# A change to a kernel

A Trainium2 kernel in raw Bass. Each change is traced through the code before it is run; then its result is given, and at the end why.

## The inputs

From the reference program:

~~~python
D_MODEL = 2048
BATCH = 1
SEQ = 256
DEPTH = 2
EXPAND = 2
W_MIX = EXPAND * D_MODEL
W_CONV = W_MIX // 2
CONV_GROUPS = 16
CONV_WIDTH = 3
N_RET_HEADS = 8
W_RET = W_MIX - W_CONV
RET_DV = W_RET // N_RET_HEADS
RET_DK = RET_DV // 2
W_QK = N_RET_HEADS * RET_DK
RET_CHUNK = 128
ROPE_THETA = 10000.0
NORM_EPS = 1e-6
W_IN_SPLITS = (W_CONV, W_CONV, W_CONV, W_CONV, W_QK, W_QK, W_RET, W_RET)
W_IN_TOTAL = sum(W_IN_SPLITS)
kernel_name = "hybrid_shortconv_retention_parallel_heads"
_drawn_inputs = setup_inputs
def setup_inputs(seed: int = 0) -> dict:
    key = jax.random.key(seed)
    ks = jax.random.split(key, 12)
    f32 = jnp.float32
    x = jax.random.normal(ks[0], (BATCH, SEQ, D_MODEL), f32)
    c = jax.random.normal(ks[1], (BATCH, D_MODEL), f32)
    offset = jax.random.randint(ks[2], (BATCH, 1), 0, 1024, dtype=jnp.int32)
    positions = jnp.arange(SEQ, dtype=jnp.int32)[None, :] + offset
    norm_pre = 1.0 + 0.05 * jax.random.normal(ks[3], (DEPTH, D_MODEL), f32)
    norm_post = 1.0 + 0.05 * jax.random.normal(ks[4], (DEPTH, D_MODEL), f32)
    w_ada = 0.1 * D_MODEL ** -0.5 * jax.random.normal(ks[5], (DEPTH, D_MODEL, 3 * D_MODEL), f32)
    b_ada = 0.01 * jax.random.normal(ks[6], (DEPTH, 3 * D_MODEL), f32)
    w_in = D_MODEL ** -0.5 * jax.random.normal(ks[7], (DEPTH, D_MODEL, W_IN_TOTAL), f32)
    conv_w = CONV_WIDTH ** -0.5 * jax.random.normal(ks[8], (DEPTH, CONV_WIDTH, W_CONV), f32)
    gn_gain = 1.0 + 0.05 * jax.random.normal(ks[9], (DEPTH, W_RET), f32)
    w_out = W_MIX ** -0.5 * jax.random.normal(ks[10], (DEPTH, W_MIX, D_MODEL), f32)
    return {"x": x, "c": c, "positions": positions, "norm_pre": norm_pre, "norm_post": norm_post,
            "w_ada": w_ada, "b_ada": b_ada, "w_in": w_in, "conv_w": conv_w,
            "gn_gain": gn_gain, "w_out": w_out}
def setup_inputs(seed=0):
    import zlib
    import numpy as np
    out = dict(_drawn_inputs(seed))
    spreads = {}
    factors = {'norm_pre': 6.423, 'norm_post': 8.0, 'b_ada': 3.971, 'gn_gain': 200.0}
    for name, (base, spread) in spreads.items():
        noise = np.random.default_rng([zlib.crc32(name.encode()), seed]).standard_normal(out[name].shape)
        drawn = base * np.exp(spread * noise) if base else spread * noise
        out[name] = __import__('jax').numpy.asarray(drawn.astype(out[name].dtype))
    for name, factor in factors.items():
        out[name] = (out[name] * factor).astype(out[name].dtype)
    return out
~~~

## The kernel

This version passes the check below. Parts that the changes do not touch are left out, as marked.

~~~python
import math
from collections import namedtuple
from contextlib import ExitStack
from itertools import chain
import numpy as np
import concourse.bass as bass
from concourse import mybir
F32 = mybir.dt.float32
F32R = mybir.dt.float32r
I32 = mybir.dt.int32
ALU = mybir.AluOpType
ACT = mybir.ActivationFunctionType
P = 128
D = 2048
S = 256
LAYERS = 2
KT = D // P
NT = S // P
# ... lines 19 to 23 left out
CONV_K = 3
# ... lines 25 to 29 left out
BLK = 512
TILES = BLK // P
CK = 4
GROUPS = KT // CK
TURNS = 4
NB = D // BLK
# ... lines 36 to 39 left out
QK, VV, GR, GC, UU, GG, GB = range(7)
BLOCKS = 7
BLOCK_COL = {VV: COL_V, GR: COL_GR, GC: COL_GC, UU: COL_U, GG: COL_G, GB: COL_GB}
OUT_ORDER = (0, 1, 2, 4, 5, 6, 7, 3)
PRM_B, PRM_PRE, PRM_GN, PRM_C, PRM_CW = 0, 96, 128, 160, 176
PRM = 272
FRONT_GROUPS = ((0, 2), (2, 2), (4, 4), (8, 4), (12, 4))
LAST_GROUP = len(FRONT_GROUPS) - 1
Chunk = namedtuple("Chunk", "out l j b g q first last k0 halves")
def chunk_table():
    table, q = [], 0
    for g, (k0, tiles) in enumerate(FRONT_GROUPS):
# ... lines 52 to 54 left out
    for l in range(LAYERS):
        for j in range(1 if l == 0 else 0, TURNS):
# ... lines 57 to 68 left out
FRONT = len(FRONT_GROUPS) * BLOCKS
# ... lines 70 to 79 left out
COLUMNS = [(0, g, None) for g in range(len(FRONT_GROUPS))] + [(1, g, i) for i in range(NT) for g in range(2)]
# ... lines 81 to 83 left out
FRONT_AFTER += [0] * BLOCKS
FRONT_CHUNKS = [(2 * g + part, kc) for g, (_, tiles) in enumerate(FRONT_GROUPS) for part in range(2)
                for kc in range(tiles)]
FRONT_FIRST = 2 * FRONT_GROUPS[0][1]
FRONT_BLOCKS = 2 * len(FRONT_GROUPS)
FRONT_SHARED = 6
FRONT_ROW = {1: 2, 4: 3, 8: 4, 11: 5, 15: 6, 18: 7, 22: 8, 25: 9}
# ... lines 91 to 103 stand in the diff
def steps(t):
    return FIRST if t == 0 else USUAL
ADA = [(part, g) for g in range(GROUPS) for part in (1, 0)]
ADA_CHUNKS = [[base(t) + s for s in at] for t, at in (
    (1, (11, 13, 15, 17)), (1, (20, 22, 23, 25)), (2, (0, 1, 2, 4)), (2, (7, 8, 10, 12)),
    (2, (15, 16, 18, 19)), (2, (22, 23, 25, 26)), (3, (2, 4, 7, 8)), (3, (12, 13, 15, 16)))]
ADA_SUM = [base(t) + s for t, s in ((1, 18), (1, 26), (2, 5), (2, 12), (2, 20), (2, 27), (3, 10), (3, 18))]
GATE_CHUNKS, GATE_SUM, GATE_AT = (0, 2, 4, 5), 6, 7
def front_after(n):
    at = FRONT_FIRST + sum(FRONT_AFTER[:n])
# ... lines 114 to 121 left out
def load_table():
    table = [("front", k, kc) for k, kc in FRONT_CHUNKS[:FRONT_FIRST]]
    for n, c in enumerate(CH):
        for m, at in enumerate(ADA_CHUNKS):
            if n in at:
                table.append(("ada", m, at.index(n)))
        if c.out and c.g in GATE_CHUNKS:
            table.append(("gate", NB * c.l + c.j, GATE_CHUNKS.index(c.g)))
# ... lines 130 to 138 left out
        at = [0] * SLOTS
# ... lines 140 to 144 left out
def build(nc, x, c, positions, norm_pre, norm_post, w_ada, b_ada, w_in, conv_w, gn_gain, w_out,
          consts, decay, out):
    ctx = ExitStack()
    with ctx:
        top = [-(-nc.sbuf_base // 64) * 64]
        def place(name, shape, dt=F32, at=None):
            offset = top[0] if at is None else at
            t = nc.alloc_sbuf_tensor_at(name, shape, dt, offset=offset)
            if at is None:
                size = 4
                for n in shape[1:]:
                    size *= n
                top[0] += -(-size // 32) * 32
            return t, offset
        def sb(name, shape, dt=F32):
            return place(name, shape, dt)[0]
        def sem(name):
            return ctx.enter_context(nc.semaphore(name))
        H, at_h = place("H", [P, KT, 2 * S], F32R)
        YC, at_yc = place("YC", [P, KT, 2 * S], F32R)
        YR, at_yr = place("YR", [P, KT, 2 * S], F32R)
        xt = sb("xt", [P, NT, D])
        stage = sb("stage", [P, SLOTS, CK, BLK])
        w_hi = sb("w_hi", [P, RING, 2, BLK], F32R)
        w_lo = sb("w_lo", [P, RING, 2, BLK], F32R)
        R1, R2, R3 = (sb(f"R{i}", [P, 4, S]) for i in (1, 2, 3))
        R4, at_r4 = place("R4", [P, 4, S])
        v_sb = sb("v_sb", [P, NT, BLK])
        dec = sb("dec", [P, 2, S])
        cos_t = sb("cos_t", [P, NT, HALF])
        sin_t = sb("sin_t", [P, NT, HALF])
        acc = sb("acc", [P, BLK])
        acc2 = sb("acc2", [P, BLK])
# ... lines 178 to 180 left out
        prm = sb("prm", [P, PRM])
        mod = sb("mod", [P, LAYERS, 2 * KT])
        ga = sb("ga", [P, LAYERS, KT])
        c_sum = sb("c_sum", [P, CK])
        c_silu = sb("c_silu", [P, KT])
# ... lines 186 to 193 left out
        mhalf = sb("mhalf", [P, 4])
        pos_i = sb("pos_i", [P, NT], I32)
        pos_f = sb("pos_f", [P, NT])
        assert top[0] <= nc.sbuf_usable_end, top
        rows, _ = place("rows", [P, 2, D], F32, at_h)
        og, _ = place("og", [P, NT, D], F32, at_h + 4 * 2 * D)
        part, _ = place("part", [P, BLOCKS, NT, BLK], F32, at_yc)
# ... lines 201 to 206 stand in the diff
        def tok(t):
            return wide(t).rearrange("p (i n) -> p i n", i=NT)
        def psum(name):
            return ctx.enter_context(nc.psum_tensor(name, [P, NT, BLK], F32))
        Z = [psum("Z0"), psum("Z1")]
        A, B = psum("A"), psum("B")
        def four(t):
            return t[:, :, :].rearrange("p a (q s) -> p (a q) s", q=2)
# ... lines 215 to 235 left out
        s_ga = sem("scale_gain_done")
# ... lines 237 to 256 left out
        s_p = sem("p_done")
        s_in = sem("inner_done")
        s_mv = sem("head_stats_done")
        s_rs = sem("head_rstd_done")
        s_yn = sem("heads_normalised")
        s_sgr = sem("silu_gr_done")
        s_mult = sem("heads_gated")
        s_tr = sem("heads_transposed")
# ... lines 265 to 272 stand in the diff
        s_trg = sem("conv_gate_transposed")
        s_ym = sem("yconv_done")
        s_yhi = sem("yconv_hi_done")
        s_ylo = sem("yconv_split")
        s_o0 = sem("out_first_tile")
        s_sq = sem("o_squared")
        s_og = sem("o_gated")
# ... lines 280 to 284 left out
        class Chain:
            def __init__(self, eng, s):
                self.eng, self.s, self.n = eng, s, 0
            def then(self, ins):
                ins.then_inc(self.s, 1)
                self.n += 1
            def wait(self):
                self.eng.wait_ge(self.s, self.n)
# ... lines 293 to 298 left out
        def taken(t, b):
            if t == 0:
                return {QK: (s_zc, 1), GR: (s_sgr, 1), UU: (s_cu, 1), GG: (s_sg, 1), GB: (s_gate, 1)}[b]
            return z_free(CH[base(t) + 4 * b].q)
        def fin(b):
            return (LAST_GROUP - 1) * BLOCKS + b + 1
        def front_tile(k, kc):
            i = PLACE["front", k, kc] % SLOTS
            cols = P * FRONT_GROUPS[k // 2][1]
            tile = front_stage[:, i, :, :].rearrange("p a n -> p (a n)").rearrange("p (a n) -> p a n", n=cols)
            return tile, s_fstage[i], STAGED["front", k, kc]
        def front_rows_of(k, kc):
            rows = CK * CK // FRONT_GROUPS[k // 2][1]
            return rows * kc, rows
        def front_acc(k):
            return acc if k % 2 == 0 else acc2
        def xt_bank(l, g):
            return A if l and g % 2 else B
# ... lines 317 to 320 left out
        def gc_buf(t):
            return part[:, GC, :, :] if t == 0 else tok(R3)
        def cu_buf(t):
            return part[:, UU, :, :] if t == 0 else tok(R2)
        def sg_buf(t):
            return part[:, GG, :, :] if t == 0 else tok(R3)
        def gate_buf(t):
            return part[:, GB, :, :] if t == 0 else tok(R2)
        def sgr_buf(t):
            return part[:, GR, :, :] if t == 0 else tok(R2)
        def yn_buf(t):
            return part[:, QK, :, :] if t == 0 else tok(R1)
# ... lines 333 to 340 stand in the diff
            if n == NEXT:
                return next_hi[:, h, :, :], next_lo[:, h, :, :]
            u = RING_NO[n, h] % RING
            return w_hi[:, u, :, :], w_lo[:, u, :, :]
        def w_free(n, h):
            if n == NEXT:
                return HALVES[AT_OUT[0, NB - 1, OUT_ORDER.index(GROUPS + 1)] + 1]
# ... lines 348 to 353 left out
        def tokens(i):
            return slice(0, S) if i is None else slice(i * P, (i + 1) * P)
# ... lines 356 to 360 left out
        def _(sp):
# ... lines 362 to 365 left out
            for what in LOADS:
# ... lines 367 to 369 left out
                if i >= SLOTS:
# ... lines 371 to 375 left out
                    else:
                        before = sum(a in ("ada", "gate") for a, _, _ in ring[:i - SLOTS])
                        sp.wait_ge(s_adac, before + 1)
                dst = stage[:, slot, :, :]
                if kind == "front":
                    k0, tiles = FRONT_GROUPS[n // 2]
# ... lines 382 to 385 left out
                elif kind == "ada":
                    part_, g = ADA[n]
                    col = part_ * D + g * BLK
                    sp.dma_start(dst, rows_of(w_ada[1, :, :], kc)[:, :, col:col + BLK]).then_inc(s_stage[slot], 16)
                elif kind == "gate":
                    col = 2 * D + (n % NB) * BLK
                    sp.dma_start(dst, rows_of(w_ada[n // NB, :, :], kc)[:, :, col:col + BLK])\
                        .then_inc(s_stage[slot], 16)
                else:
                    ch = CH[n]
                    if ch.out:
                        src = rows_of(w_out[ch.l, :, :], OUT_ORDER[ch.g])[:, :, ch.j * BLK:(ch.j + 1) * BLK]
                        sp.dma_start(dst, src).then_inc(s_stage[slot], 16)
                    else:
                        tiles = 2 * ch.halves
                        src = w_in[ch.l, ch.k0 * P:(ch.k0 + tiles) * P, :].rearrange("(a p) n -> p a n", p=P)
                        if ch.b == QK:
                            for part_ in range(2):
                                col = COL_Q + part_ * W_QK + ch.j * 2 * DK
                                sp.dma_start(dst[:, 0:tiles, part_ * 2 * DK:(part_ + 1) * 2 * DK],
                                             src[:, :, col:col + 2 * DK]).then_inc(s_stage[slot], 16)
                        else:
                            col = BLOCK_COL[ch.b] + ch.j * BLK
                            sp.dma_start(dst[:, 0:tiles, :], src[:, :, col:col + BLK]).then_inc(s_stage[slot], 16)
                    if n == 4:
                        sp.dma_start(dec[:, :, :], decay[0, :, :, :]).then_inc(s_dec, 16)
                    for t in turn_of(n):
                        if n - base(t) == steps(t).p + 6 and t < ALL_TURNS - 1:
                            sp.wait_ge(s_p, t + 1)
                            sp.dma_start(dec[:, :, :], decay[(t + 1) % TURNS, :, :, :]).then_inc(s_dec, 16)
# ... lines 416 to 422 left out
        def _(act):
            N = nc.scalar
            def cast(n, h):
# ... lines 426 to 429 left out
                N.copy(w_bufs(n, h)[0], stage[:, slot_of(n), 2 * h:2 * h + 2, :]).then_inc(s_hi, 1)
            def h_unit(l, g, half, i):
                group = g if l else max(m for m, (k0, _) in enumerate(FRONT_GROUPS) if k0 <= 4 * g + 2 * half)
                act.wait_ge(s_ga, len(FRONT_GROUPS) * l + group + 1)
# ... lines 434 to 437 left out
                for t in unit_tiles(half):
                    k = 4 * g + t
                    src = xt_bank(l, g)[:, :, t * P:(t + 1) * P]
                    dst = tmp_buf(g)[:, t, :].rearrange("p (i n) -> p i n", i=NT)
                    if i is not None:
                        src, dst = src[:, i, :], dst[:, i, :]
                    ins = N.activation(dst, src, ACT.Identity, bias=mod[:, l, k:k + 1], scale=ga[:, l, k:k + 1])
# ... lines 445 to 448 left out
            def square(l, nb, i):
# ... lines 450 to 456 left out
                N.activation(tok(R3)[:, i, :], zz[:, i, :], ACT.Square,
# ... lines 458 to 461 left out
            def x_squares(i):
                for piece in range(2):
                    act.wait_ge(s_xn, 2 * i + piece + 1)
                    junk = wide((R2, R4)[piece]) if i == 0 else part[:, piece, :, :].rearrange("p a s -> p (a s)")
                    N.activation(junk, xt[:, i, piece * D // 2:(piece + 1) * D // 2], ACT.Square,
# ... lines 467 to 469 left out
            for l in range(LAYERS):
# ... lines 471 to 476 left out
                act.dma_start(R1[48 * l:48 * l + 48, 2, 0:P],
                              conv_w[l, :, :].rearrange("k (r q) -> (k r) q", q=P)).then_inc(s_par, 16)
# ... lines 479 to 483 left out
            N.activation(c_cols[:, :, 0], prm[:, PRM_C:PRM_C + KT], ACT.Silu).then_inc(s_cs, 1)
            N.activation(c_silu[:, :], prm[:, PRM_C:PRM_C + KT], ACT.Silu).then_inc(s_cs, 1)
            act.wait_ge(s_x, 32)
            for i in range(NT):
                N.activation(part[:, 2 * i:2 * i + 2, :, :].rearrange("p a b c -> p (a b c)"), xt[:, i, :], ACT.Square,
                             accum_out=xsq[:, i, 0:1]).then_inc(s_xsq, 1)
            h_full(0, *FRONT_GROUPS[0])
            for n, ch in enumerate(CH):
                cast(n, 0)
                if n - SPILL < BLOCKS and n >= SPILL:
                    m = n - SPILL
                    act.wait_ge(s_pe, HALVES[m + 1])
                    N.copy(part[:, m, :, :], Z[m % 2][:, :, :]).then_inc(s_part, 1)
                if n == AT_IN[0, 0, 0, 2]:
                    act.wait_ge(s_ang, 1)
                    N.activation(sin_t[:, :, :], wide(R2)[:, 0:NT * HALF], ACT.Sin).then_inc(s_sin, 1)
                    N.activation(cos_t[:, :, :], wide(R2)[:, 0:NT * HALF], ACT.Sin, scale=0.5).then_inc(s_sin, 1)
# ... lines 501 to 505 left out
                if ch.out and ch.j == 0 and ch.g == 2:
                    act.wait_ge(s_pe, HALVES[AT_OUT[ch.l, 0, 0]])
                    gate_bias = b_ada[ch.l, 2 * D:3 * D]
                    act.dma_start(rows[:, 0, :], gate_bias.partition_broadcast(P)).then_inc(s_rows, 16)
                    act.dma_start(rows[:, 1, :], norm_post[ch.l, :].partition_broadcast(P)).then_inc(s_rows, 16)
# ... lines 511 to 518 left out
                if n < FRONT and ch.b == BLOCKS - 1 and ch.g < LAST_GROUP:
                    h_full(0, *FRONT_GROUPS[ch.g + 1])
# ... lines 521 to 524 left out
                for t in turn_of(n):
                    at, s = steps(t), n - base(t)
                    if s == at.qkt:
                        act.wait_ge(s_trq, t + 1)
                        if t == 0:
                            act.wait_ge(s_h, group_units(0, GROUPS - 1))
                        else:
                            act.wait_ge(*taken(t - 1, GB))
                        N.copy(R3[:, :, :], four(B)).then_inc(s_qkt, 1)
# ... lines 534 to 539 stand in the diff
                            act.wait_ge(s_fin, fin(GR))
                        else:
                            act.wait_ge(s_pe, z_done(t, GR))
                            act.wait_ge(s_rope, t + 1)
                        N.activation(sgr_buf(t), z_of(t, GR), ACT.Silu).then_inc(taken(t, GR)[0], 1)
                    if s == at.yn:
                        act.wait_ge(s_rs, t + 1)
                        act.wait_ge(s_trq, t + 1)
                        for q in range(4):
                            h, i = divmod(q, 2)
# ... lines 550 to 555 stand in the diff
                            k = 4 * (t % TURNS) + e
                            gain = prm[:, PRM_GN + KT * (t // TURNS) + k:PRM_GN + KT * (t // TURNS) + k + 1]
                            ins = N.activation(YR[:, k, 0:S], four(A)[:, e, :], ACT.Copy, scale=gain)
                        ins.then_inc(s_yrhi, 1)
                    if s == at.gcopy and t > 0:
# ... lines 561 to 575 stand in the diff
                        else:
                            act.wait_ge(s_pe, z_done(t, GG))
# ... lines 578 to 585 stand in the diff
            V = nc.vector
            me = Chain(dve, s_vd)
            def low(n, h):
                hi, lo = w_bufs(n, h)
                dve.wait_ge(s_hi, HALVES[n] + h + 1)
                V.tensor_tensor(lo, stage[:, slot_of(n), 2 * h:2 * h + 2, :], hi.bitcast(F32), ALU.subtract)\
                    .then_inc(s_lo, 1)
            def ada_chunk(what, kc, count):
# ... lines 594 to 602 left out
                for a in range(CK):
                    k = CK * kc + a
                    w = stage[:, i % SLOTS, a, :]
                    if k == 0:
                        ins = V.tensor_scalar(acc[:, :], w, c_silu[:, k:k + 1], None, ALU.mult)
                    else:
                        ins = V.scalar_tensor_tensor(acc[:, :], w, c_silu[:, k:k + 1], acc[:, :],
                                                     ALU.mult, ALU.add)
                    if a < CK - 1:
                        me.then(ins)
                        me.wait()
                    else:
                        ins.then_inc(s_adac, 1)
            def mods(k, l, part_, k0, tiles, bank):
                dve.wait_ge(s_sum, k + 1)
                cols = slice(part_ * KT + k0, part_ * KT + k0 + tiles)
                me.then(V.tensor_reduce(c_sum[:, 0:tiles], bank[:, 0:P * tiles].rearrange("p (t r) -> p t r", r=P),
                                        mybir.AxisListType.X, ALU.add))
                me.wait()
                V.tensor_tensor(mod[:, l, cols], c_sum[:, 0:tiles],
                                prm[:, PRM_B + 48 * l + cols.start:PRM_B + 48 * l + cols.stop], ALU.add)\
                    .then_inc(s_mod, 1)
            def gains(l, k0, tiles, count):
                dve.wait_ge(s_mod, count)
                V.scalar_tensor_tensor(ga[:, l, k0:k0 + tiles], mod[:, l, KT + k0:KT + k0 + tiles], 1.0,
                                       prm[:, PRM_PRE + KT * l + k0:PRM_PRE + KT * l + k0 + tiles],
                                       ALU.add, ALU.mult).then_inc(s_ga, 1)
            def h_split(l, g, half, i=None):
                k, lo = unit_tiles(half), tokens(i)
                tmp = tmp_buf(g)[:, k.start:k.stop, lo]
                k, hi = slice(4 * g + k.start, 4 * g + k.stop), slice(S + lo.start, S + lo.stop)
                unit = UNIT[l, g, half, i]
                dve.wait_ge(s_tmp, unit + 1)
                V.tensor_copy(H[:, k, lo], tmp).then_inc(s_hhi, 1)
                dve.wait_ge(s_hhi, unit + 1)
                V.tensor_tensor(H[:, k, hi], tmp, H[:, k, lo].bitcast(F32), ALU.subtract).then_inc(s_h, 1)
            def variance(src, col):
                var = var2[:, col:col + 1]
                me.then(V.tensor_reduce(var, src, mybir.AxisListType.X, ALU.add))
                me.wait()
                V.tensor_scalar(var, var, 1.0 / D, EPS, ALU.mult, ALU.add).then_inc(s_var, 1)
            def diagonal(i):
                V.tensor_scalar(diag[:, i, :], ident[:, 0:P], rs2[:, NT + i:NT + i + 1], None, ALU.mult)\
                    .then_inc(s_diag, 1)
            def gated(l, nb, i):
# ... lines 648 to 651 left out
                V.tensor_tensor(og[:, i, nb * BLK:(nb + 1) * BLK], zz[:, i, :], wide(R1)[:, 0:BLK], ALU.mult)\
                    .then_inc(s_og if i == 0 else z_free(CH[AT_OUT[l, nb, 0]].q)[0], 1)
            def gate_row(l, nb):
                dve.wait_ge(s_rows, 32 * (l + 1))
                dve.wait_ge(s_gsum, NB * l + nb + 1)
                cols = slice(nb * BLK, (nb + 1) * BLK)
                me.then(V.tensor_tensor(wide(R1)[:, 0:BLK], B[:, 0, :], rows[:, 0, cols], ALU.add))
                me.wait()
                V.tensor_tensor(wide(R1)[:, 0:BLK], wide(R1)[:, 0:BLK], rows[:, 1, cols], ALU.mult)\
# ... lines 661 to 664 left out
            def x_new(l, i, piece):
                if piece == 0:
                    dve.wait_ge(s_pow, 2 + 2 * i if l == 0 else 6 + i)
                    if i == 0:
                        dve.wait_ge(s_og, NB * (l + 1))
                    else:
                        dve.wait_ge(*z_free(CH[AT_OUT[l, NB - 1, 0]].q))
                cols = slice(piece * D // 2, (piece + 1) * D // 2)
                V.scalar_tensor_tensor(xt[:, i, cols], og[:, i, cols], rs2[:, i:i + 1], xt[:, i, cols],
                                       ALU.mult, ALU.add).then_inc(s_xn, 1)
# ... lines 675 to 680 stand in the diff
                sums = front_acc(k)[:, 0:P * FRONT_GROUPS[k // 2][1]]
                dve.wait_ge(sem_, value)
                if kc == 1:
                    dve.wait_ge(s_sum, k - 1)
                for a in range(rows_):
                    c_a = c_silu[:, at + a:at + a + 1]
                    if (kc, a) == (1, 0):
                        ins = V.tensor_scalar(sums, tile[:, a, :], c_a, None, ALU.mult)
                    else:
                        me.wait()
                        ins = V.scalar_tensor_tensor(sums, tile[:, a, :], c_a, sums, ALU.mult, ALU.add)
                    me.then(ins)
                me.wait()
                dve.sem_inc(s_fv, 1)
            def front_row(k):
                cols = slice(0, P * FRONT_GROUPS[k // 2][1])
                dve.wait_ge(s_front, front_done(k, front_last(k)))
                if k < FRONT_SHARED:
                    if k > 1:
                        dve.wait_ge(s_sum, k - 1)
                    V.tensor_copy(front_acc(k)[:, cols], A[:, k % 2, cols]).then_inc(s_row, 1)
                else:
                    V.tensor_tensor(front_acc(k)[:, cols], A[:, k % 2, cols], front_acc(k)[:, cols], ALU.add)\
                        .then_inc(s_row, 1)
            def front_mods(k):
                mods(k, 0, 1 - k % 2, *FRONT_GROUPS[k // 2], A[:, k % 2, :])
                if k % 2:
                    gains(0, *FRONT_GROUPS[k // 2], k + 1)
            V.memset(ones[:, :], 1.0).then_inc(s_ones, 1)
            V.memset(c_cols[:, :, :], 0.0).then_inc(s_ones, 1)
            for i, (col, n) in enumerate(((PRM_PRE, 80), (PRM_B, 96), (PRM_CW, 96))):
                dve.wait_ge(s_tp, i + 1)
                V.tensor_copy(prm[:, col:col + n], (Z[0], Z[0], Z[1])[i][:, i % 2, 0:n]).then_inc(s_prm, 1)
            dve.wait_ge(s_prm, 3)
            dve.wait_ge(s_xsq, 2)
            V.tensor_scalar(var2[:, NT:2 * NT], xsq[:, :, 0], 1.0 / D, EPS, ALU.mult, ALU.add).then_inc(s_var, 1)
# ... lines 717 to 725 left out
            for n, ch in enumerate(CH):
                low(n, 0)
                for m in range(BLOCKS, FRONT):
# ... lines 729 to 736 left out
                    dst = v_sb[:, :, :] if (was.g, was.b) == (LAST_GROUP, VV) else part[:, was.b, :, :]
                    V.tensor_tensor(dst, Z[m % 2][:, :, :], part[:, was.b, :, :], ALU.add).then_inc(s_fin, 1)
# ... lines 739 to 766 left out
                if n < FRONT and ch.g < LAST_GROUP:
                    if ch.b == BLOCKS - 1:
                        k0, tiles = FRONT_GROUPS[ch.g + 1]
# ... lines 770 to 774 left out
                for m, at_n in enumerate(ADA_SUM):
# ... lines 776 to 779 left out
                    if n == at_n + 2:
                        part_, g = ADA[m]
                        mods(FRONT_BLOCKS + m, 1, part_, CK * g, CK, A[:, 0, :])
                        if m % 2:
                            gains(1, CK * g, CK, FRONT_BLOCKS + m + 1)
                if ch.out and ch.g in GATE_CHUNKS:
                    kc = GATE_CHUNKS.index(ch.g)
                    ada_chunk(("gate", NB * ch.l + ch.j, kc), kc, ada_seen)
# ... lines 788 to 793 left out
                for t in turn_of(n):
                    at, s = steps(t), n - base(t)
                    if s == at.rope:
                        every = [tab[:, :, :].rearrange("p i (o f) -> p i o f", o=1).broadcast_to([P, NT, 8, HALF])
                                 for tab in (cos_t, sin_t)]
                        z = z_of(t, QK).rearrange("p i (o f) -> p i o f", f=HALF)
                        r1, r2 = (tok(r).rearrange("p i (o f) -> p i o f", f=HALF) for r in (R1, R2))
# ... lines 801 to 804 left out
                        else:
                            dve.wait_ge(s_pe, z_done(t, QK))
                            dve.wait_ge(s_trg if t > 1 else s_trq, t)
                        V.tensor_tensor(r1, z, every[0], ALU.mult)
                        V.tensor_tensor(r2, z, every[1], ALU.mult).then_inc(taken(t, QK)[0], 1)
                    if s == at.radd:
                        r1, r2 = (wide(r).rearrange("p (o e f) -> p o e f", e=2, f=HALF) for r in (R1, R2))
                        dve.wait_ge(*taken(t, QK))
                        V.tensor_tensor(r1[:, :, 0, :], r1[:, :, 0, :], r2[:, :, 1, :], ALU.subtract)
                        V.tensor_tensor(r1[:, :, 1, :], r1[:, :, 1, :], r2[:, :, 0, :], ALU.add).then_inc(s_rope, 1)
                    if s == at.p:
                        dve.wait_ge(s_sc, t + 1)
                        dve.wait_ge(s_dec, 16 * (t + 1))
                        if t == 1:
                            dve.wait_ge(s_in, 1)
                        for h in range(2):
                            V.tensor_tensor(p_buf(t)[:, h, 0:S], A[:, h, 0:S], dec[:, h, :], ALU.mult)
                            ins = V.tensor_tensor(p_buf(t)[:, h, S:S + P], A[:, h, S:S + P], dec[:, h, 0:P], ALU.mult)
                        ins.then_inc(s_p, 1)
                    if s == at.stats:
                        dve.wait_ge(s_in, t + 1)
                        for q in range(4):
                            me.then(V.bn_stats(stats[:, q, :], B[:, q // 2, (q % 2) * DV:(q % 2 + 1) * DV]))
                        me.wait()
                        if t:
                            dve.wait_ge(s_rs, t)
                        for q in range(4):
                            ins = V.bn_aggr(mv[:, q, :], stats[:, q, :])
                        ins.then_inc(s_mv, 1)
                    if s == at.mult:
                        dve.wait_ge(s_yn, t + 1)
                        dve.wait_ge(*taken(t, GR))
                        V.tensor_tensor(yn_buf(t), yn_buf(t), sgr_buf(t), ALU.mult).then_inc(s_mult, 1)
                    if s == at.yrlo:
                        dve.wait_ge(s_yrhi, t + 1)
                        for e in range(TILES):
                            k = 4 * (t % TURNS) + e
                            gain = prm[:, PRM_GN + KT * (t // TURNS) + k:PRM_GN + KT * (t // TURNS) + k + 1]
                            ins = V.scalar_tensor_tensor(YR[:, k, S:2 * S], four(A)[:, e, :], gain,
                                                         YR[:, k, 0:S].bitcast(F32), ALU.mult, ALU.subtract)
                        ins.then_inc(s_yrlo, 1)
                    if s == at.cu:
                        if t == 0:
                            dve.wait_ge(s_fin, fin(UU))
                        else:
# ... lines 850 to 883 stand in the diff
                for piece in range(2):
                    x_new(1, i, piece)
        @block.gpsimd
        def _(pool):
            G = nc.gpsimd
            me = Chain(pool, s_pd)
            def step(ins):
                me.then(ins)
                me.wait()
            def rstd(k, cols):
                pool.wait_ge(s_var, k)
                G.tensor_tensor(rs2[:, cols], var2[:, cols], mhalf[:, cols], ALU.pow).then_inc(s_pow, 1)
            step(G.memset(mhalf[:, :], -0.5))
# ... lines 897 to 900 left out
            step(G.tensor_copy(pos_f[:, :], pos_i[:, :]))
            for i in range(NT):
                step(G.tensor_scalar(ang[:, i * HALF:(i + 1) * HALF], ident[:, P:P + HALF], pos_f[:, i:i + 1], None,
                                     ALU.mult))
# ... lines 905 to 909 left out
            for scale in (2.0 ** 20, 2.0 ** 10, 1.0):
                step(G.tensor_scalar(m, ang, 1.0 / (turn * scale), None, ALU.mult))
                step(G.tensor_scalar(m, m, whole, None, ALU.add))
                step(G.tensor_scalar(m, m, whole, None, ALU.subtract))
                for piece in (c1, c2, c3):
                    step(G.tensor_scalar(u, m, piece * scale, None, ALU.mult))
                    step(G.tensor_tensor(ang, ang, u, ALU.subtract))
            edge = float(np.nextafter(np.float32(math.pi), np.float32(0)))
            step(G.tensor_scalar(ang, ang, edge, None, ALU.min))
            step(G.tensor_scalar(ang, ang, -edge, None, ALU.max))
            pool.sem_inc(s_ang, 1)
            pool.wait_ge(s_sin, 2)
            half_angle = cos_t[:, :, :]
# ... lines 923 to 930 stand in the diff
                me.wait()
                me.then(G.tensor_tensor(rs4[:, :], rs4[:, :], mhalf[:, :], ALU.pow))
                me.then(G.tensor_scalar(nb4[:, :], mv[:, :, 0], -1.0, None, ALU.mult))
                me.wait()
                G.tensor_tensor(nb4[:, :], nb4[:, :], rs4[:, :], ALU.mult).then_inc(s_rs, 1)
                if t == TURNS - 1:
                    for i in range(NT):
# ... lines 938 to 942 left out
        def _(pe):
# ... lines 944 to 955 left out
            def products(n, h, i):
                ch = CH[n]
                z = Z[ch.q % 2]
                for a in (2 * h, 2 * h + 1):
                    k = ch.k0 + a
                    if ch.out:
                        y, k = (YC, k) if k < KT else (YR, k - KT)
                    else:
                        y = H
                    hh, hl = y[:, k, i * P:(i + 1) * P], y[:, k, S + i * P:S + (i + 1) * P]
# ... lines 966 to 992 left out
            def front_chunk(k, kc):
# ... lines 994 to 998 left out
                for a in range(rows_):
                    col = COL * (a % CK)
                    ins = T.matmul(A[col:col + COL, k % 2, 0:P * FRONT_GROUPS[k // 2][1]], c_cols[:, at + a, :],
# ... lines 1002 to 1004 left out
            def over_partitions(bank, src=acc, tiles=TILES):
# ... lines 1006 to 1008 left out
            def front_sum(k):
                pe.wait_ge(s_row, k + 1)
                over_partitions(A[:, k % 2, :], front_acc(k), FRONT_GROUPS[k // 2][1])
            def x_columns(l, g, tile=None):
                k0, tiles = (CK * g, CK) if l else FRONT_GROUPS[g]
# ... lines 1014 to 1019 left out
            def turned(dst, src):
                for e in range(4):
                    for i in range(NT):
                        ins = T.transpose(dst[:, e, i * P:(i + 1) * P], src[:, i, e * P:(e + 1) * P], I)
                return ins
# ... lines 1025 to 1036 left out
            for n, ch in enumerate(CH):
# ... lines 1038 to 1044 left out
                if n not in chain(*BY_TILES):
                    z_wait(n)
                    for h in range(ch.halves):
# ... lines 1048 to 1050 left out
                        if ch.out and ch.j == 0 and h == 0:
                            g = OUT_ORDER[ch.g]
                            pe.wait_ge(s_ylo if g < GROUPS else s_yrlo, TURNS * ch.l + g % GROUPS + 1)
# ... lines 1054 to 1059 left out
                if n < FRONT and ch.g < LAST_GROUP:
                    if ch.b == 1:
                        pe.wait_ge(s_tmp, FRONT_GROUPS[ch.g + 1][0] // 2)
                        x_columns(0, ch.g + 1)
                if n in FRONT_SUM:
                    front_sum(FRONT_SUM[n])
                if n == NEXT + 1:
                    pe.wait_ge(s_tmp, group_units(1, 1))
                    x_columns(1, 3)
                for m, at_n in enumerate(ADA_SUM):
                    if n == at_n:
                        pe.wait_ge(s_adac, GROUPS * (m + 1))
# ... lines 1072 to 1078 stand in the diff
                            pe.wait_ge(s_yrlo, t + 1)
                        over_partitions(A[:, 0, :])
                if ch.out and ch.g == GATE_SUM:
                    m = NB * ch.l + ch.j
                    pe.wait_ge(s_adac, GROUPS * (len(ADA) + m + 1))
                    pe.wait_ge(s_cv, TURNS * (ch.l + 1))
                    if m:
                        pe.wait_ge(s_gp, m)
                    T.matmul(B[:, 0, :], ones[:, :], acc[:, :], start=True, stop=True).then_inc(s_gsum, 1)
                for t in turn_of(n):
                    at, s = steps(t), n - base(t)
                    if s == at.trq:
                        pe.wait_ge(s_rope, t + 1)
# ... lines 1092 to 1106 stand in the diff
                            T.matmul(A[:, h, 0:S], k[:, 0:P], q, start=True, stop=True)
                            ins = T.matmul(A[:, h, S:S + P], k[:, P:S], q[:, P:S], start=True, stop=True)
                        ins.then_inc(s_sc, 1)
                    if s == at.inner:
                        pe.wait_ge(s_p, t + 1)
                        if t == 0:
                            pe.wait_ge(s_fin, fin(VV))
                        else:
                            pe.wait_ge(*taken(t, VV))
                        for h in range(2):
                            v0, v1 = (v_sb[:, i, h * DV:(h + 1) * DV] for i in range(NT))
                            p = p_buf(t)
                            T.matmul(B[:, h, 0:DV], p[:, h, 0:P], v0, start=True, stop=True)
                            T.matmul(B[:, h, DV:2 * DV], p[:, h, P:2 * P], v0, start=True, stop=False)
                            ins = T.matmul(B[:, h, DV:2 * DV], p[:, h, 2 * P:3 * P], v1, start=False, stop=True)
                        ins.then_inc(s_in, 1)
                    if s == at.tr:
                        pe.wait_ge(s_mult, t + 1)
                        pe.wait_ge(s_p, t + 1 if t else 2)
                        pe.wait_ge(s_mod, FRONT_BLOCKS + sum(m_at + 2 <= n for m_at in ADA_SUM))
# ... lines 1127 to 1146 stand in the diff
    cst[:, :P] = np.eye(P, dtype=np.float32)
    cst[:, P:] = f[None, :]
    gamma = 1.0 - 2.0 ** (-5.0 - np.arange(HEADS))
    diff = np.arange(S)[None, :] - np.arange(P)[:, None]
    dec = np.where(diff[None] >= 0, gamma[:, None, None] ** np.maximum(diff, 0)[None], 0.0) * DK ** -0.5
    dec = dec.reshape(TURNS, 2, P, S).transpose(0, 2, 1, 3)
    return cst, np.ascontiguousarray(dec.astype(np.float32))
_INS = ["x", "c", "positions", "norm_pre", "norm_post", "w_ada", "b_ada", "w_in", "conv_w", "gn_gain", "w_out"]
def kernel(**inputs):
# ... lines 1156 to 1166 left out
    args.append(nc.dram_tensor("out", (1, S, D), F32, kind="ExternalOutput").ap())
# ... lines 1168 to 1170 left out
~~~

## The check

Each version is built for the chip and then run in the instruction-level simulator with its race detector on. The run must end, and the outputs must be finite and agree with the reference within bounds. A version can fail by a data race, a semaphore race, a deadlock, NaN or inf, wrong values, a read of memory that it has not written, or a refusal by the build. The simulator fills memory that was never written with NaN and refuses most reads of bytes that still belong to an earlier tile. The race detector takes semaphore waits and drains, with what follows from them, as order. Queue order serves between TensorE's matmuls and transposes, except in the row-tile case below; on another engine it does not order a compute instruction's write after an earlier compute instruction's read, whatever the distance. It also counts as data races, when nothing orders them, two engines on one PSUM bank and 32-partition quadrant, reads included; two matmuls from different row tiles of one tiling mode into one bank and quadrant; and two Pool instructions in which different Q7 cores both read or both write the same 16 partitions, the cores being counted from each operand's start partition. A wait on an engine's compute instruction covers its earlier compute instructions. Most reads of SBUF or PSUM bytes last written under another tensor's name are refused, padding included.

## Change 1, to the kernel above

~~~diff
--- before.py
+++ after.py
@@ -91,13 +91,13 @@
 FRONT_SUM = {1: 2, 4: 3, 8: 4, 11: 5, 16: 6, 18: 7, 23: 8, 25: 9}
 FRONT_MOD = {3: 2, 6: 3, 10: 4, 13: 5, 18: 6, 20: 7, 25: 8, 27: 9}
 Steps_at = namedtuple("Steps_at", "rope radd trq qkt v scores p inner stats sgr yn mult tr yrhi yrlo"
-                      " gcopy cu trc y0 conv sg gate trg ymul yhi ylo")
+                      " gcopy cu back tap sg gate ymul trg yhi ylo")
 USUAL = Steps_at(rope=5, radd=6, trq=6, qkt=8, v=9, scores=7, p=9, inner=9, stats=11, sgr=13, yn=13, mult=14,
-                 tr=14, yrhi=16, yrlo=17, gcopy=17, cu=21, trc=21, y0=23, conv=24, sg=25, gate=29, trg=29,
-                 ymul=31, yhi=32, ylo=33)
+                 tr=14, yrhi=16, yrlo=17, gcopy=17, cu=21, back=22, tap=(22, 24, 25), sg=25, gate=29,
+                 ymul=30, trg=30, yhi=32, ylo=33)
 FIRST = Steps_at(rope=2, radd=3, trq=4, qkt=6, v=3, scores=6, p=8, inner=9, stats=11, sgr=7, yn=13, mult=13,
-                 tr=17, yrhi=19, yrlo=20, gcopy=99, cu=8, trc=9, y0=11, conv=12, sg=9, gate=10, trg=21,
-                 ymul=23, yhi=24, ylo=25)
+                 tr=17, yrhi=19, yrlo=20, gcopy=99, cu=8, back=9, tap=(9, 11, 12), sg=9, gate=10,
+                 ymul=15, trg=21, yhi=23, ylo=24)
 ALL_TURNS = LAYERS * TURNS
 def base(t):
     return AT_IN[0, 0, 0, LAST_GROUP] if t == 0 else AT_IN[t // TURNS, t % TURNS, 0, 0]
@@ -201,6 +201,10 @@
         next_hi, _ = place("next_hi", [P, 2, 2, BLK], F32R, at_yr)
         next_lo, _ = place("next_lo", [P, 2, 2, BLK], F32R, at_yr + 4 * 4 * BLK)
         front_stage, _ = place("front_stage", [P, SLOTS, CK, BLK], F32, at_yr)
+        taps = [place(f"taps{j}", [P, CONV_K, BLK], F32, at_yr + 4 * 2 * S * 4 * (j + 1) + (0 if j else 4 * 2 * S * 4))[0]
+                for j in range(TURNS - 1)]
+        behind = [place(f"behind{j}", [P, 2, NT, BLK], F32, at_yc + 4 * 2 * S * 4 * j)[0] for j in range(TURNS)]
+        behind_0, _ = place("behind_0", [P, 2, NT, BLK], F32, at_yr + 4 * 2 * S * 4)
         c_cols, _ = place("c_cols", [P, KT, COL], F32, at_r4)
         def wide(t):
             return t[:, :, :].rearrange("p a s -> p (a s)")
@@ -265,8 +269,9 @@
         s_yrhi = sem("yret_hi_done")
         s_yrlo = sem("yret_split")
         s_cu = sem("cu_done")
-        s_trc = sem("cu_transposed")
-        s_y0 = sem("conv_last_tap")
+        s_taps = sem("conv_taps_loaded")
+        s_zero = sem("first_tokens_zeroed")
+        s_back = [sem(f"cu_moved_back{n}") for n in (1, 2)]
         s_cv = sem("conv_done")
         s_sg = sem("silu_g_done")
         s_gate = sem("conv_gate_done")
@@ -333,8 +338,11 @@
         def p_buf(t):
             at = part[:, VV, :, :].rearrange("p a s -> p (a s)") if t < 2 else wide(R4)
             return at[:, 0:2 * 3 * P].rearrange("p (h s) -> p h s", h=2)
-        def cu_bank(t):
-            return four(A if t == 0 else B)
+        def behind_buf(t):
+            return behind[t % TURNS] if t else behind_0
+        def tap_row(t, k):
+            row = taps[t % TURNS][:, k, :] if t % TURNS < TURNS - 1 else v_sb[:, k, :] if k < 2 else acc2[:, :]
+            return row.rearrange("p (o f) -> p o f", o=1).broadcast_to([P, NT, BLK])
         def gate_bank(t):
             return four(B if t == 0 else A)
         def w_bufs(n, h):
@@ -534,6 +542,8 @@
                     if s == at.v and t > 0:
                         act.wait_ge(s_pe, z_done(t, VV))
                         act.wait_ge(s_in, t)
+                        if t == TURNS:
+                            act.wait_ge(s_cv, t)
                         N.copy(v_sb[:, :, :], z_of(t, VV)).then_inc(taken(t, VV)[0], 1)
                     if s == at.sgr:
                         if t == 0:
@@ -550,6 +560,16 @@
                             ins = N.activation(yn_buf(t)[:, i, h * DV:(h + 1) * DV], B[:, h, i * DV:(i + 1) * DV],
                                                ACT.Identity, bias=nb4[:, q:q + 1], scale=rs4[:, q:q + 1])
                         ins.then_inc(s_yn, 1)
+                    if s == (at.yn if t else 2):
+                        if t == 0:
+                            act.wait_ge(s_ga, len(FRONT_GROUPS))
+                        else:
+                            act.wait_ge(s_cv, t)
+                        j = t % TURNS
+                        for k in range(CONV_K):
+                            row = conv_w[t // TURNS, k, j * BLK:(j + 1) * BLK]
+                            dst = taps[j][:, k, :] if j < TURNS - 1 else v_sb[:, k, :] if k < 2 else acc2[:, :]
+                            act.dma_start(dst, row.partition_broadcast(P)).then_inc(s_taps, 16)
                     if s == at.yrhi:
                         act.wait_ge(s_tr, t + 1)
                         for e in range(TILES):
@@ -561,15 +581,14 @@
                         act.wait_ge(s_pe, z_done(t, GC))
                         act.wait_ge(s_sc, t + 1)
                         N.copy(gc_buf(t), z_of(t, GC)).then_inc(taken(t, GC)[0], 1)
-                    if s == at.y0:
-                        act.wait_ge(s_trc, t + 1)
-                        act.wait_ge(s_in, t + 1)
-                        if t:
-                            act.wait_ge(s_ylo, t)
-                        for e in range(TILES):
-                            w = PRM_CW + 48 * (t // TURNS) + KT * (CONV_K - 1) + 4 * (t % TURNS) + e
-                            ins = N.activation(R4[:, e, :], cu_bank(t)[:, e, :], ACT.Copy, scale=prm[:, w:w + 1])
-                        ins.then_inc(s_y0, 1)
+                    if s == at.back:
+                        act.wait_ge(*taken(t, UU))
+                        act.wait_ge(s_zero, t + 1)
+                        cu, b = cu_buf(t), behind_buf(t)
+                        for n_back in (1, 2):
+                            to = b[:, n_back - 1, :, :]
+                            act.dma_start(to[n_back:P, :, :], cu[0:P - n_back, :, :]).then_inc(s_back[n_back - 1], 16)
+                            act.dma_start(to[0:n_back, 1, :], cu[P - n_back:P, 0, :]).then_inc(s_back[n_back - 1], 16)
                     if s == at.sg:
                         if t == 0:
                             act.wait_ge(s_fin, fin(GG))
@@ -578,8 +597,8 @@
                             act.wait_ge(*taken(t, UU))
                         N.activation(sg_buf(t), z_of(t, GG), ACT.Silu).then_inc(taken(t, GG)[0], 1)
                     if s == at.yhi:
-                        act.wait_ge(s_ym, t + 1)
-                        N.copy(YC[:, 4 * (t % TURNS):4 * (t % TURNS) + 4, 0:S], R4[:, :, :]).then_inc(s_yhi, 1)
+                        act.wait_ge(s_trg, t + 1)
+                        N.copy(YC[:, 4 * (t % TURNS):4 * (t % TURNS) + 4, 0:S], gate_bank(t)).then_inc(s_yhi, 1)
             squares(1, NB - 1)
         @block.vector
         def _(dve):
@@ -675,6 +694,25 @@
             def x_end(i):
                 dve.wait_ge(s_xsq, 2 + 2 * i + 2)
                 variance(xsq[:, i, :], NT + i)
+            def conv_tap(t, n_back):
+                row, b = tap_row(t, CONV_K - 1 - n_back), behind_buf(t)
+                if n_back == 0:
+                    dve.wait_ge(s_taps, 16 * CONV_K * (t + 1))
+                    dve.wait_ge(s_in, t + 1)
+                    if t:
+                        dve.wait_ge(s_trg, t)
+                    dve.wait_ge(*taken(t, UU))
+                    me.then(V.tensor_tensor(tok(R4), cu_buf(t), row, ALU.mult))
+                    return
+                at_ = b[:, n_back - 1, :, :]
+                dve.wait_ge(s_back[n_back - 1], 32 * (t + 1))
+                me.then(V.tensor_tensor(at_, at_, row, ALU.mult))
+                me.wait()
+                ins = V.tensor_tensor(tok(R4), tok(R4), at_, ALU.add)
+                if n_back == CONV_K - 1:
+                    ins.then_inc(s_cv, 1)
+                else:
+                    me.then(ins)
             def front_rows(k, kc):
                 tile, sem_, value = front_tile(k, kc)
                 at, rows_ = front_rows_of(k, kc)
@@ -850,34 +888,25 @@
                             dve.wait_ge(s_pe, z_done(t, UU))
                             dve.wait_ge(*taken(t, GC))
                         V.tensor_tensor(cu_buf(t), z_of(t, UU), gc_buf(t), ALU.mult).then_inc(taken(t, UU)[0], 1)
-                    if s == at.conv:
-                        dve.wait_ge(s_y0, t + 1)
-                        for back in (1, 2):
-                            for e in range(TILES):
-                                w = PRM_CW + 48 * (t // TURNS) + KT * (CONV_K - 1 - back) + 4 * (t % TURNS) + e
-                                ins = V.scalar_tensor_tensor(R4[:, e, back:S], cu_bank(t)[:, e, 0:S - back],
-                                                             prm[:, w:w + 1], R4[:, e, back:S], ALU.mult, ALU.add)
-                                if back == 1:
-                                    me.then(ins)
-                            if back == 1:
-                                me.wait()
-                        ins.then_inc(s_cv, 1)
+                    for n_back in range(CONV_K):
+                        if s == at.tap[n_back]:
+                            conv_tap(t, n_back)
                     if s == at.gate:
                         if t == 0:
                             dve.wait_ge(s_fin, fin(GB))
                         else:
                             dve.wait_ge(s_pe, z_done(t, GB))
-                            dve.wait_ge(s_trc, t + 1)
+                            dve.wait_ge(s_cv, t + 1)
                         dve.wait_ge(*taken(t, GG))
                         V.tensor_tensor(gate_buf(t), z_of(t, GB), sg_buf(t), ALU.mult).then_inc(taken(t, GB)[0], 1)
                     if s == at.ymul:
-                        dve.wait_ge(s_trg, t + 1)
+                        dve.wait_ge(*taken(t, GB))
                         dve.wait_ge(s_cv, t + 1)
-                        V.tensor_tensor(R4[:, :, :], gate_bank(t), R4[:, :, :], ALU.mult).then_inc(s_ym, 1)
+                        V.tensor_tensor(tok(R4), gate_buf(t), tok(R4), ALU.mult).then_inc(s_ym, 1)
                     if s == at.ylo:
                         dve.wait_ge(s_yhi, t + 1)
                         k = slice(4 * (t % TURNS), 4 * (t % TURNS) + 4)
-                        V.tensor_tensor(YC[:, k, S:2 * S], R4[:, :, :], YC[:, k, 0:S].bitcast(F32), ALU.subtract)\
+                        V.tensor_tensor(YC[:, k, S:2 * S], gate_bank(t), YC[:, k, 0:S].bitcast(F32), ALU.subtract)\
                             .then_inc(s_ylo, 1)
             for i in range(NT):
                 o_end(1, i)
@@ -923,8 +952,19 @@
             step(G.tensor_tensor(half_angle, half_angle, half_angle, ALU.mult))
             step(G.tensor_scalar(half_angle, half_angle, -2.0, 1.0, ALU.mult, ALU.add))
             pool.sem_inc(s_tab, 1)
+            def zeros(t):
+                for n_back in (1, 2):
+                    ins = G.memset(behind_buf(t)[0:n_back, n_back - 1, 0, :], 0.0)
+                    if n_back == 1:
+                        me.then(ins)
+                me.wait()
+                ins.then_inc(s_zero, 1)
+            pool.wait_ge(s_ga, len(FRONT_GROUPS))
+            zeros(0)
             for t in range(ALL_TURNS):
                 pool.wait_ge(s_mv, t + 1)
+                if t:
+                    zeros(t)
                 if t:
                     pool.wait_ge(s_yn, t)
                 me.then(G.tensor_scalar(rs4[:, :], mv[:, :, 1], EPS, None, ALU.add))
@@ -1072,7 +1112,7 @@
                         pe.wait_ge(s_mod, FRONT_BLOCKS + m)
                         t, s = max((t, n - base(t)) for t in turn_of(n))
                         if s < USUAL.scores:
-                            pe.wait_ge(s_ym, t)
+                            pe.wait_ge(s_ylo, t)
                         elif s < USUAL.tr:
                             pe.wait_ge(s_p, t + 1)
                         else:
@@ -1092,15 +1132,16 @@
                         if t == 0:
                             pe.wait_ge(s_tmp, group_units(0, GROUPS - 1))
                         else:
-                            pe.wait_ge(s_cv, t)
                             pe.wait_ge(s_yn, t)
+                        if t > 1:
+                            pe.wait_ge(s_ylo, t - 1)
                         if t == TURNS:
                             pe.wait_ge(s_tmp, group_units(1, GROUPS - 1))
                         turned(four(B), tok(R1)).then_inc(s_trq, 1)
                     if s == at.scores:
                         pe.wait_ge(s_qkt, t + 1)
                         if t:
-                            pe.wait_ge(s_ym if t > 1 else s_cv, t)
+                            pe.wait_ge(s_ylo if t > 1 else s_p, t)
                         pe.wait_ge(s_mod, FRONT_BLOCKS + sum(m_at + 2 <= n for m_at in ADA_SUM))
                         for h in range(2):
                             q, k = R3[:, h, :], R3[:, 2 + h, :]
@@ -1127,20 +1168,11 @@
                         if t == 1:
                             pe.wait_ge(s_yrlo, 1)
                         turned(four(A), yn_buf(t)).then_inc(s_tr, 1)
-                    if s == at.trc:
-                        pe.wait_ge(*taken(t, UU))
-                        if t:
-                            pe.wait_ge(s_yn, t + 1)
-                        else:
-                            pe.wait_ge(s_p, 1)
-                        if t == 1:
-                            pe.wait_ge(s_ym, 1)
-                        turned(cu_bank(t), cu_buf(t)).then_inc(s_trc, 1)
                     if s == at.trg:
-                        pe.wait_ge(*taken(t, GB))
+                        pe.wait_ge(s_ym, t + 1)
                         pe.wait_ge(s_yrlo if t else s_yn, t + 1 if t else 2)
                         pe.wait_ge(s_mod, FRONT_BLOCKS + sum(m_at + 2 <= n for m_at in ADA_SUM))
-                        turned(gate_bank(t), gate_buf(t)).then_inc(s_trg, 1)
+                        turned(gate_bank(t), tok(R4)).then_inc(s_trg, 1)
 def constants():
     f = (np.float32(10000.0) ** (-np.arange(HALF, dtype=np.float32) / np.float32(HALF))).astype(np.float32)
     cst = np.zeros((P, P + HALF), np.float32)
~~~

### Trace

1. Diff hunks in order.
 - Step tables: trc/y0/conv go; back, tap and an earlier ymul arrive.
 - New names taps0..2 and behind_0 over YR, behind0..3 over YC.
 - Semaphores: s_trc, s_y0 go; s_taps, s_zero, s_back[0..1] come.
 - tap_row and behind_buf replace cu_bank.
 - ACT: v waits s_cv at t==4; tap loads; back DMAs; yhi reads gate_bank.
 - DVE: conv_tap; gate waits s_cv; ymul works in token layout; ylo reads gate_bank.
 - Pool: zeros(t).
 - PE: s_ym waits become s_ylo; trq drops s_cv; trc is gone; trg transposes tok(R4).

2. Layout in bytes. YR and YC hold 2048 per k, 8192 per four k, 32768 in all. behind[j] is 2*2*512*4 = 8192 at 8192j, so behind3 ends at 32768. behind_0 is YR 8192..16384 (k 4..7). taps0 sits at 8192+8192 = 16384, taps1 also at 16384, taps2 at 24576; each is 6144, the last ending at 30720. Nothing leaves its region and no SBUF is added.

3. Do taps0 and taps1 clash? The load for t=1 follows `act.wait_ge(s_cv, t)`, and s_cv 1 comes from the last add of turn 0, after DVE consumed all three rows. Turn 2's YR k 8..11 write waits s_tr 3, behind DVE's turn 1 taps. Turn 3's k 12..15 write likewise follows turn 2's taps2 reads. Each row is read under the name that wrote it. Closed.

4. Does front_stage, also at at_yr, still hold live data at n=30, when taps0 loads? ACT waits s_ga 5. The fifth gain follows s_sum 10, s_row 10 and so every front_rows read and front matmul. Pool waits the same value before zeros(0). Closed.

5. Turn 3 rows go to v_sb[:,0], v_sb[:,1] and acc2. The load stands after the yn block, whose s_rs 4 follows s_mv 4 and s_in 4, so inner(3) has read v_sb. The next v_sb write, at t==4, waits s_cv 4. acc2 was last read in the printed code by front_sum(9), covered by s_ga. Turn 7 repeats this with no later v copy.

6. behind over part. behind1 covers part GR and GC, behind2 covers UU and GG, behind3 covers GB plus 4096 bytes. zeros(1) waits s_mv 2 (DVE n=46), after mult(0) at n=41 and cu(0) at n=36. UU's readers in turn 0 are tap0 and the four DMAs, whose s_back counts DVE awaited before s_cv 1. GB's reader is ymul(0) at n=43, before zeros(2) or zeros(3). In turn 4, behind0 follows layer 0's out matmuls through s_in 5 and s_mv 5. yhi(t) overwrites behind only after s_trg, which follows s_ym and the taps. Closed.

7. behind_0 (YR k 4..7): yrhi(1) writes there at n=51 after s_tr 2, which follows s_mult 2 on DVE, later than tap 2 of turn 0 at n=40. next_lo shares these bytes only at the layer's end.

8. Is the shifted buffer fully written? For n_back=2, rows 2..127 of both tiles, rows 0..1 of tile 1, and the memset of rows 0..1 of tile 0 cover everything. Row 2-n_back is the tap weight, which matches the old index. conv_w[l,k,512j:512j+512] is a one-dimensional row broadcast like b_ada's. The multiplied operand is [P,2,512] against [P,1,512] broadcast. Values agree.

9. Semaphore counts. Each s_back gets 2*16 = 32 per turn and DVE waits 32(t+1); the next turn's DMAs start after taken(t+1, UU), which DVE reaches past those waits. s_taps gets 48 per turn, with the s_cv wait between turns. The Trainium skill's DMA page warns about two DMAs in flight sharing a semaphore under partial waits; only full counts are waited here. s_zero sits on the second memset; both start at partition 0, so the same core serves them.

10. Could DVE's R4 chain race? tap0 waits s_in t+1 (PE's reads of p_buf) and s_trg t (PE's transpose reads of the last product). tap 1 multiplies, `me.wait()`, adds, counts; tap 2's `me.wait()` covers that add. The final add increments s_cv, and ymul waits it. p(t+1) writes R4 after s_sc t+2, and PE ran trg(t) before those scores. c_cols bytes are overwritten at t=0 after s_in 1, later than all front matmuls.

11. R2: the gate write at s=29 would hit cu while DMAs read it; `dve.wait_ge(s_cv, t + 1)` follows both s_back waits. rope(t+1) follows s_trg, which follows ymul's read of gate_buf. R3's write at qkt(t+1) waits taken(t, GB).

12. PSUM B: trg(0) at n=49 waits s_yn 2. yhi(0) is at n=51; ylo(0) at n=52 waits s_yhi, so ACT and DVE do not meet. trq(2) waits s_ylo 1. trq(1) needs only s_yn 1 now, since the conv no longer reads a bank.

13. PSUM A: trg(t≥1) waits s_yrlo and the mods. scores(t>1) waits s_ylo t, covering both late readers. scores(1) waits s_p 1; turn 0 no longer puts cu in A, so p was the last reader. The ADA sum at base(2)+5 waits s_ylo 2; later sums wait s_p or s_yrlo. The gate sum's s_cv is a DVE increment past mult, hence past yn. Closed.

14. Deadlock? At n=37 DVE tap0 waits s_in 1, and PE runs inner(0) in that same iteration after products(37). The placing of low(37,1) is in lines left out (788 to 793 or before), so this pair is not fully provable. inner itself needs s_p 1 from DVE n=36 and fin(VV), both earlier. PE trg at s=30 needs ymul at DVE s=30, which waits only DVE results. ACT back(0) at n=37 needs s_cu from n=36 and zeros(0). PE's s_ylo 2 at base(2)+5 needs DVE ylo in that iteration, before rope(2); trg(1) is earlier. No printed cycle appears.

15. Legality: transposes stay F32 to F32; yhi writes F32R from PSUM; ylo takes one PSUM input; Pool touches only SBUF. Two semaphores are added net.

16. Forecast: no printed line shows a fault. The riskiest new access is the overwrite of cu in R2 beside the move-back DMAs, closed by gate's s_cv wait behind both s_back counts. The remaining doubt is the same-iteration wait at n=37.

Verdict before the run: it passes the check (chance of passing: 82 in 100).

### Result

The version passed the check. It also gave the right result on a Trainium2 chip.

## Why change 1 passed

A near version failed with a semaphore race:

~~~text
SemaphoreRace: DVE (I-3318) waits for semaphore $162 cu_moved_back >= 32, which can be met by Activation (I-1179) (incremented it to 16), Activation (I-1180) (incremented it to 32) and also by Activation (I-1181) (incremented it to 48), Activation (I-1182) (incremented it to 64): on hardware the wait may pass after either.
~~~

From that version to this one:

~~~diff
--- before.py
+++ after.py
@@ -272,5 +272,5 @@
         s_taps = sem("conv_taps_loaded")
         s_zero = sem("first_tokens_zeroed")
-        s_back = sem("cu_moved_back")
+        s_back = [sem(f"cu_moved_back{n}") for n in (1, 2)]
         s_cv = sem("conv_done")
         s_sg = sem("silu_g_done")
@@ -588,6 +588,6 @@
                         for n_back in (1, 2):
                             to = b[:, n_back - 1, :, :]
-                            act.dma_start(to[n_back:P, :, :], cu[0:P - n_back, :, :]).then_inc(s_back, 16)
-                            act.dma_start(to[0:n_back, 1, :], cu[P - n_back:P, 0, :]).then_inc(s_back, 16)
+                            act.dma_start(to[n_back:P, :, :], cu[0:P - n_back, :, :]).then_inc(s_back[n_back - 1], 16)
+                            act.dma_start(to[0:n_back, 1, :], cu[P - n_back:P, 0, :]).then_inc(s_back[n_back - 1], 16)
                     if s == at.sg:
                         if t == 0:
@@ -706,5 +706,5 @@
                     return
                 at_ = b[:, n_back - 1, :, :]
-                dve.wait_ge(s_back, 64 * t + 32 * n_back)
+                dve.wait_ge(s_back[n_back - 1], 32 * (t + 1))
                 me.then(V.tensor_tensor(at_, at_, row, ALU.mult))
                 me.wait()
~~~

The easiest place to break is the shifted copy of cu. In each turn ACT starts four `act.dma_start` moves back to back, two for each `n_back`, and DVE must read one half of `behind_buf(t)` when only that half's pair is known to have landed.

What keeps it right is one semaphore per pair: `.then_inc(s_back[n_back - 1], 16)` with `dve.wait_ge(s_back[n_back - 1], 32 * (t + 1))`. Only two DMAs feed each count within a turn, so 32 is reachable only when both are complete. The next turn's pair starts after `act.wait_ge(*taken(t, UU))`, and DVE produces that cu after its earlier tap waits, so turns cannot mix.

The near version used one `s_back` and waited for `64 * t + 32 * n_back`. At t = 0 the tap with `n_back` = 1 waits for 32 while four DMAs add 64. The message names exactly this: `cu_moved_back >= 32`, met by I-1179 and I-1180, or also by I-1181 and I-1182. The second pair's completions could fill the first pair's count.

The rule is in the message, and the Trainium skill's DMA page agrees: DMA completion is not FIFO, and with a shared semaphore a wait can pass before the earlier DMA has landed.

The trace in hindsight. The forecast was right. Step 9 decided it: 32 per semaphore per turn, full counts only, and the next pair held behind taken(t+1, UU).

Step 10 is false at t = 0: "p(t+1) writes R4 after s_sc t+2, and PE ran trg(t) before those scores". p(1) writes `part[:, VV]`, and scores(1) is at n = 42, before trg(0) at n = 49.

Step 11 is false at t = 0: "rope(t+1) follows s_trg". rope(1) waits `s_trq`; gate_buf(0) lies in part GB, so nothing is lost.

Step 14's open doubt, DVE's wait on s_in at n = 37 against the unprinted place of low(37, 1), is settled: no deadlock. Step 7's remark on next_lo also rested on left-out lines.

To carry over. When a change issues several DMAs back to back and a consumer waits for them in parts, check that each increment of that semaphore which a wait does not count is ordered after the wait or after the increments that the wait counts; issue order does not say which DMAs filled the count.
